# A change to a kernel

A Trainium2 kernel in raw Bass. Each change is traced through the code before it is run; then its result is given, and at the end why.

## The inputs

From the reference program:

~~~python
D_MODEL = 1024
BATCH = 1
SEQ = 512
DEPTH = 1
N_HEADS = 8
HEAD_DIM = 64
ATT_WIDTH = N_HEADS * HEAD_DIM
PATTERNS = ((128, 1), (512, 4), (2048, 16))
SSM_GROUPS = 16
SSM_GROUP_CH = 16
SSM_WIDTH = SSM_GROUPS * SSM_GROUP_CH
SSM_STATE = 64
D_FF = 2048
CONV_W = 3
IN_WIDTH = 3 * ATT_WIDTH + SSM_WIDTH + 2 * D_MODEL
EPS = 1e-6
NEG_INF = -1e30
DEPTH_2 = 2
MIX_WIDTH = D_MODEL
ATTN_HEADS = 8
ATTN_HEAD_DIM = 64
ATTN_DIM = ATTN_HEADS * ATTN_HEAD_DIM
CONV_DIM = D_MODEL // 4
CONV_WIDTH = 3
POOL_WINDOWS = (2, 4, 8, 16)
N_POOL_GROUPS = len(POOL_WINDOWS)
POOL_DIM = D_MODEL // 4
POOL_GD = POOL_DIM // N_POOL_GROUPS
D_FF_2 = 2816
Q_BLOCK = 128
RMS_EPS = 1e-6
SPLIT_SIZES = (ATTN_DIM, ATTN_DIM, ATTN_DIM, CONV_DIM, CONV_DIM, CONV_DIM, POOL_DIM)
IN_PROJ_WIDTH = sum(SPLIT_SIZES)
SPLIT_POINTS = tuple(int(v) for v in np.cumsum(SPLIT_SIZES)[:-1])
_drawn_inputs = setup_inputs
def setup_inputs(seed=0):
    out = dict(first_inputs(seed))
    for name, value in second_inputs(seed + 1).items():
        if name != "x":
            out[name + "_2"] = value
    return out
def setup_inputs(seed=0):
    import zlib
    import numpy as np
    out = dict(_drawn_inputs(seed))
    spreads = {}
    factors = {'g_mix': 8.0,
     'b_gate': 8.0,
     'a_re': 64.0,
     'a_im': 60.408,
     'log_dt': 64.0,
     'b_re': 64.0,
     'b_im': 64.0,
     'c_re': 64.0,
     'c_im': 64.0,
     'b_glu': 8.0,
     'g_ffn': 6.137,
     'b_conv': 8.0}
    for name, (base, spread) in spreads.items():
        noise = np.random.default_rng([zlib.crc32(name.encode()), seed]).standard_normal(out[name].shape)
        drawn = base * np.exp(spread * noise) if base else spread * noise
        out[name] = __import__('jax').numpy.asarray(drawn.astype(out[name].dtype))
    for name, factor in factors.items():
        out[name] = (out[name] * factor).astype(out[name].dtype)
    return out
~~~

## The kernel

This version passes the check below. Parts that the changes do not touch are left out, as marked.

~~~python
from contextlib import ExitStack
import concourse.bass as bass
from concourse import mybir
F32 = mybir.dt.float32
F32R = mybir.dt.float32r
BF16 = mybir.dt.bfloat16
ALU = mybir.AluOpType
ACT = mybir.ActivationFunctionType
P = 128
T = 512
D = 1024
DC = D // P
# ... lines 13 to 15 left out
TB = T // P
# ... lines 17 to 20 left out
STRIDE = 4
CHUNKS = T // STRIDE
HALF1 = 8
HALF2 = 11
RING = HALF2 * P
IN1, MERGE1, OUT1 = 0, 15, 19
FFN1 = 22
FFN1_HALF = HALF1 + DC // 2
LAYER0 = FFN1 + 2 * FFN1_HALF
FIRST_OF_NORM = 1
# ... lines 31 to 35 left out
COLS = {}
# ... lines 37 to 45 left out
TABS = {}
# ... lines 47 to 53 left out
CONV_STEPS = 2
# ... lines 55 to 60 left out
class Steps:
    def __init__(self, eng, sem):
        self.eng, self.sem, self.at, self.calls = eng, sem, 0, 0
    def __call__(self, ins):
        ins.then_inc(self.sem, 1)
        self.at = self.at + 1
        self.calls += 1
        self.eng.wait_ge(self.sem, self.at)
    def enter(self, i, per_turn):
        start = self.at
        self.at = i * per_turn + start
        return start
def program(nc, d):
    ctx = ExitStack()
    with ctx:
        def sb(name, shape, dt=F32):
            return ctx.enter_context(nc.sbuf_tensor(name, shape, dt))
        def sem(name):
            return ctx.enter_context(nc.semaphore(name))
# ... lines 80 to 84 left out
        u_lo = sb("u_lo", [P, DC, T], F32R)
# ... lines 86 to 94 left out
        mod = sb("mod", [P, 48])
        amp = sb("amp", [P, 16])
        c_act = sb("c_act", [P, 8])
# ... lines 98 to 107 left out
        def slot(n, k=1):
            return arena[:, n * T:(n + k) * T]
# ... lines 110 to 112 left out
        sq, x_acc, std, ux = slots(0, 2), slot(2), slot(3), slots(4, 2)
# ... lines 114 to 133 left out
        def in_h(name, at, shape):
            return nc.alloc_sbuf_tensor_at(name, [P] + shape, F32, offset=h_at + at * T * 4)
        C_grown = in_h("C_grown", 0, [2, SSM_TILES, STRIDE + 1, 32])
        K_small = in_h("K_small", 5, [SSM_TILES, P])
        ada_in_h = in_h("ada_in_h", 5, [3, 2 * D])
# ... lines 139 to 142 left out
        ada_late = in_h("ada_late", 17, [2 * D])
        ada_in_u = nc.alloc_sbuf_tensor_at("ada_in_u", [P, 4, 2 * D], F32, offset=u_at)
# ... lines 145 to 147 left out
        within = f_all[:, 6 * T:8 * T].rearrange("p (i n) -> p i n", i=SSM_TILES)
        B_turn = slot(12, 4).rearrange("p (r i n) -> p r i n", r=2, i=SSM_TILES)
        B_grown = slot(8, 4).rearrange("p (r i m c) -> p r i m c", r=2, i=SSM_TILES, m=STRIDE)
# ... lines 151 to 158 stand in the diff
        unit_bank, stat_bank, score, mix, out_bank = banks[0:2], banks[2], banks[3:5], banks[5:7], banks[7]
        z_bank = banks[3:7]
        consts_loaded = sem("consts_loaded")
        x_loaded = sem("x_loaded")
        cols_loaded, masks_loaded = sem("cols_loaded"), sem("masks_loaded")
        ada_loaded = [sem(f"ada_loaded{i}") for i in range(DC)]
# ... lines 165 to 174 left out
        lo_ready = sem("lo_ready")
        unit_done = sem("unit_done")
        taken = [sem(f"taken{i}") for i in range(2)]
# ... lines 178 to 183 stand in the diff
        sq_ready = sem("sq_ready")
        sq_used = sem("sq_used")
        fsq_ready = sem("fsq_ready")
# ... lines 187 to 212 left out
        sig_ready, ym_done, merged_ready, mhi_ready, m_ready = (
            sem(n) for n in ("sig_ready", "ym_done", "merged_ready", "mhi_ready", "m_ready"))
# ... lines 215 to 226 left out
        def col(name, i=0, n=1):
            return cols[:, bass.ds(COLS[name][0] + i, n)]
        def tab(name, a=0, b=None):
            at, n = TABS[name]
            return tabs[:, at + a:at + (n if b is None else b)]
# ... lines 232 to 237 left out
        def ffn2(l, s, half=0):
# ... lines 239 to 247 left out
        def _(sp_eng):
            e = sp_eng
            e.dma_start(cols[:], d["cols"]).then_inc(cols_loaded, 16)
            def load(p, s, src, n):
                if not isinstance(p, int) or p > 0:
                    e.wait_ge(lo_ready, 2 * p + s - 1)
                e.dma_start(raw[:, s, 0:n], src).then_inc(raw_loaded[s], 16)
            def load_pairs(p0, w, first, pairs):
                n = w.shape[2]
                with e.Fori(0, pairs) as i:
                    for s in range(2):
                        load(p0 + i, s, w[bass.ds(first + 2 * i + s, 1), :, :].rearrange("a p n -> p (a n)"), n)
            for k in range(DC):
                e.dma_start(ada_first[k], d["w_ada"][k]).then_inc(ada_loaded[k], 16)
# ... lines 262 to 265 left out
                if k == 5:
                    for s in range(2):
                        load(0, s, d["w_in"][s], D)
# ... lines 269 to 273 left out
            load_pairs(1, d["w_in"], 2, 1)
            for s in range(2):
                e.wait_ge(taken[s], 2)
            for m in range(STRIDE):
# ... lines 278 to 280 left out
                if m == 1:
                    load_pairs(2, d["w_in"], 4, 1)
            load_pairs(3, d["w_in"], 6, 2)
            e.wait_ge(k_taken, 2)
            for m in range(STRIDE):
                at = 32 * (STRIDE - 1 - m)
                e.dma_start(within[32 * m:32 * m + 32, :, at:P], K_small[0:32, :, 0:P - at]).then_inc(within_loaded, 16)
            load_pairs(5, d["w_in"], 10, MERGE1 - 5)
            e.wait_ge(y_taken, 2)
            for n in range(STRIDE):
# ... lines 291 to 311 stand in the diff
                        e.wait_ge(first_done, 2 * (q - 1) + s + 1)
                    else:
                        e.wait_ge(merged_ready, DC)
                    e.dma_start(first_raw[:, s, :], w[first + s]).then_inc(first_loaded[s], 16)
            def turn_heads(l, j):
# ... lines 317 to 319 left out
                    for h in range(2):
                        e.wait_ge(taken[h], mix2(l) + 2 * j + 2)
                for src, out in ((q_st, q_turned), (k_st, k_turned)):
# ... lines 323 to 331 stand in the diff
            for l in range(LAYERS):
                for s in range(2):
                    for half in range(2):
                        n, p0 = 2 * (2 * l + s) + half, ffn2(l, s, half)
                        skip = 1 - half
                        load_pairs(p0 + skip, d["w_gate_up"], 2 * HALF2 * n + 2 * skip, HALF2 - skip)
                        load_pairs(p0 + HALF2, d["w_down2"], DC * n, DC // 2)
# ... lines 339 to 342 left out
                    if s == 0:
                        for n in range(1, MIX2_IN):
                            for h in range(2):
                                load(mix2(l) + n, h, d["w_in2"][2 * MIX2_IN * l + 2 * n + h], D)
                                if h == 0 and n in (2, 4, 6, 8):
                                    turn_heads(l, n // 2 - 1)
                        load_pairs(mix2(l) + MIX2_IN, d["w_out2"], DC * l, 2)
                        e.wait_ge(cat_ready, 4 * l + 4)
                        load_first(FIRST_OF_NORM + 3 * l + 2, d["w_gate_up"], 4 * HALF2 * (2 * l + 1))
                        load_pairs(mix2(l) + MIX2_IN + 2, d["w_out2"], DC * l + 4, DC // 2 - 2)
# ... lines 353 to 361 left out
        def _(e):
# ... lines 363 to 373 left out
            for l in range(LAYERS):
                for s in range(2):
                    for half in range(2):
                        p0, skip = ffn2(l, s, half), 1 - half
# ... lines 378 to 385 left out
        def _(e):
            def unit(p, s, hi, lo, ks, bank=None, first=0, before=None, signal=True, free=1):
                bank = unit_bank[s] if bank is None else bank
# ... lines 389 to 441 left out
            def norm(r):
# ... lines 443 to 448 left out
                token_sums(out_bank, 1, f_sq, 2).then_inc(sums_ready, 1)
# ... lines 450 to 485 left out
            def mixer2(l):
# ... lines 487 to 498 left out
                def head_pair(j):
                    J = HEAD_PAIRS * l + j
# ... lines 501 to 552 left out
                for m in range(2):
                    e.wait_ge(pool_in, 2 * l + m + 1)
                    e.matmul(score[m][:], pool_w[:, m, :], pooled[:, m, :], start=True, stop=True).then_inc(pool_done, 1)
# ... lines 556 to 559 left out
                        e.wait_ge(cat_ready, 4 * l + c - HEAD_PAIRS + 1)
                with e.Fori(0, DC // 2) as i:
                    unit(pm + MIX2_IN + i, 0, from_h, from_h_lo, EIGHT,
# ... lines 563 to 582 stand in the diff
                        e.wait_ge(x_added, c + 1)
# ... lines 584 to 590 stand in the diff
                for m in range(4):
                    t = 4 * n + m
                    mm = e.transpose(bank[:, m * P:(m + 1) * P],
                                     B_grown[:, t // SSM_TILES, t % SSM_TILES, :, :].rearrange("p m c -> p (m c)"),
                                     tab("ident"))
# ... lines 596 to 598 left out
            def inputs():
                e.wait_ge(B_ready, 4)
                e.wait_ge(us_chunked, 16 * 4 * STRIDE)
                for n, bank in enumerate((*score, *mix)):
                    for m in range(4):
                        i = 4 * (n % 2) + m
                        mm = e.matmul(bank[:, m * P:(m + 1) * P], B_turn[:, n // 2, i, :], us_chunk[:, i, :],
                                      start=True, stop=True)
                    mm.then_inc(bu_done, 1)
            def within_stride(n):
# ... lines 609 to 611 left out
                for m in range(4):
                    for part in range(2):
                        mm = e.matmul(stat_bank[0:32, m * P:(m + 1) * P], B_grown[:, part, 4 * n + m, 0, :],
# ... lines 615 to 617 left out
            def outputs(n):
# ... lines 619 to 622 left out
                for m in range(4):
                    i, at = 4 * n + m, m * P
# ... lines 625 to 658 left out
            for j in range(HEAD_PAIRS):
# ... lines 660 to 670 left out
                for n, (p, s) in enumerate(((1, 1), (2, 0), (2, 1), (3, 0))):
# ... lines 672 to 686 left out
            for m in range(2):
                for k in range(2):
                    mm = e.matmul(score[m][:], tab("w_glu", 256 * k + P * m, 256 * k + P * m + P),
                                  gelu_y[:, k, :], start=k == 0, stop=k == 1)
                mm.then_inc(glu_done, 1)
# ... lines 692 to 716 stand in the diff
            e.wait_ge(sq_ready, DC)
            token_sums(out_bank, 1, sq[:, 1, :], 2).then_inc(x1_sums, 1)
            keep_warm(4)
            e.wait_ge(x1_inverse, 1)
            for b in range(TB):
                mm = e.matmul(stat_bank[:, b * P:(b + 1) * P], inv_f[:, b:b + 1].broadcast_to([P, P]), tab("ident"),
# ... lines 723 to 727 left out
            for c in EIGHT:
                e.wait_ge(u1_full, c + 1)
                for s in range(2):
                    mm = e.matmul(score[s][:], first_raw[:, s, c * P:(c + 1) * P], u1[:, c, :], start=c == 0,
# ... lines 732 to 734 left out
            for half in range(2):
                p0 = FFN1 + half * FFN1_HALF
                if half == 0:
                    unit(p0 + 1, 0, from_u, from_u_lo, EIGHT, before=lambda c: e.wait_ge(u_ready, DC + c + 1))
                    in_unit(p0 + 1, 1)
# ... lines 740 to 745 stand in the diff
                for s_ffn in range(2):
                    k_norm = 2 * s_ffn
                    for half in range(2):
# ... lines 749 to 752 left out
                        with e.Fori(2 - 2 * half, HALF2) as i:
# ... lines 754 to 760 left out
        def _(e):
# ... lines 762 to 764 left out
            def refill(p, s, n=D):
# ... lines 766 to 768 left out
                e.activation(w_hi[:, s, 0:n], raw[:, s, 0:n], ACT.Copy).then_inc(hi_ready, 1)
            def square(q, c):
                if c >= 2:
                    e.wait_ge(sq_used, 1 + DC * q + c - 1)
                e.activation(sq[:, c % 2, :], x[:, c, :], ACT.Square).then_inc(sq_ready, 1)
            def token_root(out, src):
                e.activation(out, src, ACT.Sqrt, bias=eps[:], scale=1.0 / D).then_inc(root_ready, 1)
# ... lines 776 to 782 left out
            def norm(r, p, part, g):
# ... lines 784 to 798 left out
                for c in range(DC):
                    e.wait_ge(x_ready, DC * r + c + 1)
                    e.activation(u_all[:, c, :], x[:, c, :], ACT.Identity,
                                 scale=col("norm_g", 2 * r * DC + c)).then_inc(u_full, 1)
                    e.wait_ge(u_full, DC * r + c + 1)
                    e.activation(u_hi[:, c, :], u_all[:, c, :], ACT.Copy).then_inc(uhi_ready, 1)
# ... lines 805 to 810 left out
                e.activation(rstd[:], mix[1][:], ACT.Copy).then_inc(rstd_ready, 1)
            def post_gain(r):
                table, at = (cols, COLS["norm_g"][0]) if r % 3 == 2 else (half_g, 0)
                return lambda c: table[:, bass.ds(at + (2 * r - 1) * DC + c, 1)]
            def root():
                e.activation(std, stat_bank[:], ACT.Sqrt, bias=eps[:], scale=1.0 / D).then_inc(std_ready, 1)
            def shifted(n, shift):
                e.wait_ge(mod_ready, n + 1)
                for c in range(DC):
                    e.wait_ge(ux_ready, DC * n + c + 1)
                    e.activation(u_hi[:, c, :], ux[:, c % 2, :], ACT.Identity,
                                 bias=mod[:, shift + c:shift + c + 1]).then_inc(uhi_ready, 1)
            e.wait_ge(cols_loaded, 16)
            e.activation(c_act[:], col("c", 0, 8), ACT.Silu).then_inc(cact_ready, 1)
            e.activation(co[:, 0, :], col("log_dt", 0, 8), ACT.Exp).then_inc(ssm_act, 1)
            e.wait_ge(ssm_vec, 1)
            e.activation(co[:, 3, :], co[:, 1, :], ACT.Exp)
            e.activation(co[:, 7, :], co[:, 5, :], ACT.Sin)
            e.activation(co[:, 8, :], co[:, 6, :], ACT.Sin).then_inc(ssm_act, 1)
            e.wait_ge(x_loaded, 16)
# ... lines 831 to 844 stand in the diff
                e.activation(slot(12 + n), bank[:], ACT.Copy).then_inc(B_ready, 1)
            for s in range(2):
                refill(IN1 + 1, s)
                e.activation(us[:, s, :].rearrange("p (s k) -> p s k", s=STRIDE),
                             unit_bank[s].rearrange("p (k s) -> p s k", s=STRIDE), ACT.Copy).then_inc(taken[s], 1)
            def stage_q():
                e.activation(q_st, unit_bank[0][:], ACT.Copy, scale=-ATT_SCALE).then_inc(taken[0], 1)
            refill(in_pair(0, 1), 0)
            stage_q()
            def gate(s, g):
                settled()
                e.activation(gates[:, bass.ds(g, 1), :].rearrange("p a t -> p (a t)"), unit_bank[s][:],
                             ACT.Identity, bias=col("b_gate", g)).then_inc(taken[s], 1)
            def take_out(j):
                e.wait_ge(pv_done, j + 1)
                e.activation(h_hi[:, 7 + j, :], out_bank[:], ACT.Copy).then_inc(ohi_ready, 1)
            def heads(j):
# ... lines 862 to 875 left out
                e.activation(k_st, unit_bank[1][:], ACT.Copy).then_inc(taken[1], 1)
                if j:
                    take_out(j - 1)
                else:
                    for n, bank in enumerate((*score, *mix)):
                        e.wait_ge(bu_done, n + 1)
                        e.activation(f[:, n, :], bank[:], ACT.Copy).then_inc(bu_ready, 1)
                refill(in_pair(j, 2), 0)
                e.activation(vT_st, unit_bank[0][:], ACT.Copy).then_inc(taken[0], 1)
                for n, (p, s) in enumerate(((2, 1), (3, 0), (3, 1), (4, 0))):
# ... lines 886 to 894 left out
                    if j == 0 and n < 2:
                        e.wait_ge(k_done, n + 1)
                        e.activation(K_small[0:32, 4 * n:4 * n + 4, :].rearrange("p i n -> p (i n)"),
                                     stat_bank[0:32, :], ACT.Copy).then_inc(k_taken, 1)
                    if last and n in (1, 2):
                        e.wait_ge(y_done, n)
                        e.activation(y_chunk[:, 4 * n - 4:4 * n, :].rearrange("p i k -> p (i k)"), stat_bank[:],
                                     ACT.Copy).then_inc(y_taken, 1)
# ... lines 903 to 910 left out
            refill(MERGE1, 0, 6 * P)
            gate(0, 3 * HEAD_PAIRS + 2)
            for m in range(2):
                e.wait_ge(glu_done, m + 1)
                e.activation(glu_s[:, m, :], score[m][:], ACT.Sigmoid, bias=col("b_glu", m)).then_inc(glu_ready, 1)
            for m in range(2):
                e.wait_ge(yy_ready, m + 1)
                e.activation(h_hi[:, 5 + m, :].rearrange("p (k s) -> p k s", s=STRIDE),
                             ssm_y[:, m, :].rearrange("p (s k) -> p k s", s=STRIDE), ACT.Copy).then_inc(yhi_ready, 1)
            refill(MERGE1, 1, 6 * P)
            gate(1, 3 * HEAD_PAIRS + 3)
            by_branch = gates.rearrange("p (g c) t -> p g c t", g=2)
            def merge(i, n):
                for s in range(2):
                    g = by_branch[:, :, bass.ds(2 * i + s, 1), :].rearrange("p g a t -> p g (a t)")
                    settled()
                    e.activation(g, g, ACT.Sigmoid).then_inc(sig_ready, 1)
                for s in range(2):
                    refill(MERGE1 + i + 1, s, n)
# ... lines 930 to 940 stand in the diff
                        refill(p0 + c // 2 + 1, c % 2)
# ... lines 942 to 948 stand in the diff
            squares_along(0, OUT1, DC - 1)
            e.wait_ge(x1_summed, 1)
            e.activation(root_f, f_sum, ACT.Sqrt, bias=eps[:], scale=1.0 / D).then_inc(x1_root, 1)
            e.wait_ge(mod_ready, 2)
            for c in range(DC):
                e.wait_ge(ux_ready, DC + c + 1)
                e.activation(u1[:, c, :], ux[:, c % 2, :], ACT.Identity,
                             bias=mod[:, 24 + c:25 + c]).then_inc(u1_full, 1)
                e.wait_ge(u1_full, c + 1)
                e.activation(u_hi[:, c, :], u1[:, c, :], ACT.Copy).then_inc(uhi_ready, 1)
                if c == 1:
                    refill(FFN1 + 1, 1)
            e.preload_act_table_set("silu_and_others")
            for half in range(2):
                p0 = FFN1 + half * FFN1_HALF
                def hidden1(i, first=False):
                    banks = score if first else unit_bank
                    if not first:
                        refill(p0 + i + 1, 0)
                    if first:
                        e.wait_ge(first_done, 1)
                    else:
                        e.wait_ge(unit_done, 2 * (p0 + i) + 1)
                    e.wait_ge(prep_ready, 2)
                    e.activation(a_pad[:, 2:T + 2], banks[0][:], ACT.Copy).then_inc(first_taken if first else taken[0], 1)
                    e.wait_ge(conv_ready, HALF1 * half + i + 1)
                    e.activation(ffn_s, ffn_u, ACT.Silu).then_inc(silu_ready, 1)
                    if first:
                        e.wait_ge(first_taken, 2)
                    else:
                        refill(p0 + i + 1, 1)
                        e.wait_ge(taken[1], p0 + i + 2)
                        settled()
                    e.activation(h_hi[:, bass.ds(i, 1), :].rearrange("p a t -> p (a t)"), ffn_h,
                                 ACT.Copy).then_inc(hhi_ready, 1)
# ... lines 984 to 993 left out
            for l in range(LAYERS):
                for s_ffn in range(2):
                    e.preload_act_table_set("silu_and_others")
                    r = 3 * l + 2 * s_ffn + 1
                    for half in range(2):
                        p0 = ffn2(l, s_ffn, half)
                        h0 = 16 + 44 * l + 22 * s_ffn + HALF2 * half
                        def hidden(i, n, ahead=True):
# ... lines 1002 to 1011 left out
                            e.activation(h_hi[:, bass.ds(i, 1), :].rearrange("p a t -> p (a t)"), ffn_h,
                                         ACT.Copy).then_inc(hhi_ready, 1)
# ... lines 1014 to 1032 left out
                    for j in range(HEAD_PAIRS):
                        J = HEAD_PAIRS * l + j
                        def sizes(h):
                            at = 16 * J + 2 * TB * h
# ... lines 1037 to 1041 left out
                        def logs(h):
                            at = 16 * J + 2 * TB * h
                            for n in range(TB):
                                az = softp[:, TB - 1 - n, 0:(n + 1) * P]
                                e.wait_ge(act_step, at + n + 1)
                                e.activation(az, az, ACT.Exp, scale=-1.0).then_inc(act_step, 1)
                            for n in range(TB):
                                az = softp[:, TB - 1 - n, 0:(n + 1) * P]
                                e.wait_ge(act_step, at + TB + n + 1)
# ... lines 1051 to 1072 left out
                        e.activation(h_hi[:, j, :], out_bank[:], ACT.Copy).then_inc(ohi2_ready, 1)
                    for m in range(2):
                        e.wait_ge(conv2_ready, 2 * l + m + 1)
                        e.activation(h_hi[:, 4 + m, :], cx[:, 2 + m, :], ACT.Copy).then_inc(chi_ready, 1)
                    for m in range(2):
                        e.wait_ge(pool_done, 2 * l + m + 1)
                        settled()
                        e.activation(h_hi[:, 6 + m, :], score[m][:], ACT.Identity,
                                     scale=col("pool_scale", 2 * l + m)).then_inc(phi_ready, 1)
# ... lines 1082 to 1085 left out
        def _(e):
# ... lines 1087 to 1092 left out
            def flat(ap):
                return ap.rearrange("p a t -> p (a t)")
# ... lines 1095 to 1170 left out
            def grow(out, n, re, im, conj):
# ... lines 1172 to 1175 left out
                p1, p2 = (arena[:, at * T:at * T + 128 * n].rearrange("p (i m c) -> p i m c", i=SSM_TILES, m=n)
                          for at in (21, 23))
# ... lines 1178 to 1188 left out
            grow(B_grown, STRIDE, b_bar[:, 0, :, :], b_bar[:, 1, :, :], False)
            e.sem_inc(B_padded, 1)
            e.wait_ge(masks_loaded, 16)
# ... lines 1192 to 1206 stand in the diff
                for c in range(DC):
                    if c >= 2:
                        e.wait_ge(u_ready, DC * n + c - 1)
# ... lines 1210 to 1214 left out
            def shift_lo(n, c, shift):
                e.wait_ge(uhi_ready, DC * n + c + 1)
                e.scalar_tensor_tensor(u_lo[:, c, :], ux[:, c % 2, :], mod[:, shift + c:shift + c + 1],
# ... lines 1218 to 1273 left out
            def split_out(j):
                e.wait_ge(ohi_ready, j + 1)
                e.tensor_tensor(h_lo[:, j, :], out_bank[:], as32(h_hi[:, 7 + j, :]), ALU.subtract).then_inc(o_taken, 1)
            def heads(j):
# ... lines 1278 to 1291 left out
                def take_probs(n):
# ... lines 1293 to 1296 left out
                    e.tensor_copy(pT(h, b).rearrange("p i t -> p (i t)"), mix[h][:, 0:(b + 1) * P]).then_inc(
# ... lines 1298 to 1306 left out
                e.tensor_copy(v_nat.rearrange("p i d -> p (i d)"), out_bank[:]).then_inc(v_ready, 1)
# ... lines 1308 to 1323 left out
            for m in range(2):
                e.scalar_tensor_tensor(ssm_y[:, m, :], us[:, m, :], col("d_skip", m), y_raw[:, m, :], ALU.mult,
# ... lines 1326 to 1337 left out
            for i in range(DC // 2):
                for s in range(2):
                    p, c = MERGE1 + i, 2 * i + s
                    g_att = flat(gates[:, bass.ds(c, 1), :])
# ... lines 1342 to 1372 stand in the diff
            e.tensor_reduce(f_sum, out_bank[:, 0:2 * TB].rearrange("p (b n) -> p b n", n=2),
                            mybir.AxisListType.X, ALU.add).then_inc(x1_summed, 1)
            e.wait_ge(x1_root, 1)
            e.reciprocal(inv_f, root_f).then_inc(x1_inverse, 1)
            e.wait_ge(x1_spread, 1)
            for c in range(DC):
                if c >= 2:
                    e.wait_ge(u1_full, c - 1)
                e.scalar_tensor_tensor(ux[:, c % 2, :], x[:, c, :], amp[:, 8 + c:9 + c], stat_bank[:], ALU.mult,
                                       ALU.mult).then_inc(ux_ready, 1)
            for c in range(DC):
                e.wait_ge(uhi_ready, DC + c + 1)
                e.tensor_tensor(u_lo[:, c, :], u1[:, c, :], as32(u_hi[:, c, :]), ALU.subtract).then_inc(u_ready, 1)
            step(e.memset(a_pad[:, 0:2], 0.0))
            e.sem_inc(prep_ready, 1)
            for half in range(2):
                p0 = FFN1 + half * FFN1_HALF
                def hidden1(i, first=False):
                    c = HALF1 * half + i
                    if first:
                        e.wait_ge(first_taken, 1)
                    else:
                        e.wait_ge(taken[0], p0 + i + 2)
                        settled()
                    step(e.tensor_scalar(ffn_u, a_pad[:, 2:T + 2], col("w_conv", c), col("b_conv", c),
                                         ALU.mult, ALU.add))
                    step(e.scalar_tensor_tensor(ffn_u, a_pad[:, 1:T + 1], col("w_conv", 16 + c), ffn_u,
                                                ALU.mult, ALU.add))
                    e.scalar_tensor_tensor(ffn_u, a_pad[:, 0:T], col("w_conv", 32 + c), ffn_u,
                                           ALU.mult, ALU.add).then_inc(conv_ready, 1)
                    e.wait_ge(silu_ready, c + 1)
                    if first:
                        e.wait_ge(first_done, 2)
                        e.tensor_tensor(ffn_h, score[1][:], ffn_s, ALU.mult).then_inc(first_taken, 1)
                    else:
                        e.wait_ge(unit_done, 2 * (p0 + i) + 2)
                        e.tensor_tensor(ffn_h, unit_bank[1][:], ffn_s, ALU.mult).then_inc(taken[1], 1)
                    e.wait_ge(hhi_ready, c + 1)
                    e.tensor_tensor(flat(h_lo[:, bass.ds(i, 1), :]), ffn_h, as32(flat(h_hi[:, bass.ds(i, 1), :])),
# ... lines 1412 to 1424 stand in the diff
                if ahead:
                    e.memset(gf_acc, 0.0)
                if crossed:
                    e.memset(cross_acc, 0.0)
                start, calls = step.at, step.calls
                def row(ap, c):
                    return flat(ap[:, bass.ds(c, 1), :])
# ... lines 1432 to 1434 left out
                def add_cross(p, s, c):
                    e.wait_ge(taken[s], p + 2)
                    settled()
                    step(e.scalar_tensor_tensor(cross, row(x, c), g(c), row(f, c), ALU.mult, ALU.mult))
# ... lines 1439 to 1500 left out
            def take_new(p, s, c):
                settled()
                e.tensor_copy(flat(f[:, bass.ds(c, 1), :]), unit_bank[s][:]).then_inc(taken[s], 1)
# ... lines 1504 to 1506 left out
            def post_gain(r):
                table, at = (cols, COLS["norm_g"][0]) if r % 3 == 2 else (half_g, 0)
# ... lines 1509 to 1520 left out
            for l in range(LAYERS):
# ... lines 1522 to 1526 left out
                for s_ffn in range(2):
                    r = 3 * l + 2 * s_ffn + 1
                    for half in range(2):
                        p0 = ffn2(l, s_ffn, half)
                        h0 = 16 + 44 * l + 22 * s_ffn + HALF2 * half
                        def hidden(i, first=False):
                            p, banks = p0 + i, score if first else unit_bank
                            done, at = (first_done, 2 * (FIRST_OF_NORM + r - 1)) if first else (unit_done, 2 * p)
                            e.wait_ge(done, at + 1)
                            g = e.tensor_tensor(ffn_g, banks[0][:], rstd[:], ALU.mult)
                            g.then_inc(first_taken if first else taken[0], 1)
                            e.wait_ge(done, at + 2)
# ... lines 1539 to 1547 left out
                            e.tensor_tensor(flat(h_lo[:, bass.ds(i, 1), :]), ffn_h,
                                            as32(flat(h_hi[:, bass.ds(i, 1), :])), ALU.subtract).then_inc(h_ready, 1)
# ... lines 1550 to 1596 left out
                    def split_out(j):
                        e.wait_ge(ohi2_ready, HEAD_PAIRS * l + j + 1)
                        e.tensor_tensor(h_lo[:, j, :], out_bank[:], as32(h_hi[:, j, :]), ALU.subtract).then_inc(o2_taken, 1)
                    def head_pair(j):
                        J = HEAD_PAIRS * l + j
# ... lines 1602 to 1640 left out
                        e.tensor_copy(v_nat.rearrange("p i d -> p (i d)"), out_bank[:]).then_inc(v2_ready, 1)
# ... lines 1642 to 1661 left out
                    e.tensor_tensor(k_st, score[1][:], rstd[:], ALU.mult).then_inc(first_taken, 1)
# ... lines 1663 to 1683 left out
def _layout(a):
# ... lines 1685 to 1691 left out
    row, colm = np.arange(P)[:, None], np.arange(P)[None, :]
# ... lines 1693 to 1730 left out
    out["w_merge"] = np.concatenate([_tiles(lead["w_proj_ssm"]), _tiles(lead["w_proj_att"])], axis=2)
    out["w_out"] = _tiles(lead["w_out"])
    up = _tiles(lead["w_up"]).reshape(2, 16, P, D)
# ... lines 1734 to 1763 left out
~~~

## The check

Each version is built for the chip and then run in the instruction-level simulator with its race detector on. The run must end, and the outputs must be finite and agree with the reference within bounds. A version can fail by a data race, a semaphore race, a deadlock, NaN or inf, wrong values, a read of memory that it has not written, or a refusal by the build. The simulator fills memory that was never written with NaN and refuses most reads of bytes that still belong to an earlier tile.

## Change 1, to the kernel above

~~~diff
--- before.py
+++ after.py
@@ -151,8 +151,10 @@
         b_bar = slot(25)[:, 0:2 * SSM_TILES * SSM_CH].rearrange("p (r i c) -> p r i c", r=2, i=SSM_TILES)
         ada_in_f = f.rearrange("p (n c) t -> p n (c t)", c=4)
         ada_first = [ada_in_u[:, n, :] for n in range(4)] + [ada_in_h[:, n, :] for n in range(3)] + [slot(12, 4)]
-        ada_rest = [ada_in_f[:, 0, :], ada_in_f[:, 1, :], ada_late[:]]
-        ada_row = [slot(20), slot(21), slot(20)]
+        ada_gate = f.rearrange("p (n c) t -> p n (c t)", c=2)
+        ada_shift = [ada_late[:], ada_in_f[:, 0, :], ada_in_f[:, 1, :]]
+        ada_row = slot(20)
+        gate_sum, shift_sum, gate2_sum = slot(20, 2), slot(18, 4), slot(24, 2)
         x_sq = slots(0, 8)
         banks = [ctx.enter_context(nc.psum_tensor(n, [P, T], F32)) for n in
                  ("unit_bank0", "unit_bank1", "stat_bank", "score0", "score1", "mix0", "mix1", "out_bank")]
@@ -178,6 +180,7 @@
         cact_ready = sem("cact_ready")
         ada_used = sem("ada_used")
         row_ready, mod_turned = sem("row_ready"), sem("mod_turned")
+        ada_added = sem("ada_added")
         x_squared, x_added = sem("x_squared"), sem("x_added")
         mod_ready = sem("mod_ready")
         prep_ready = sem("prep_ready")
@@ -291,21 +294,32 @@
                 for q in range(4):
                     e.dma_start(by_step(y_raw[32 * q:32 * q + 32], n),
                                 head_of(y_chunk[32 * n:32 * n + 32], q)).then_inc(y_loaded, 16)
-            def load_ada(n):
-                if n >= 3:
-                    e.wait_ge(ada_used, DC + n - 2)
-                else:
+            def load_ada_gate(k, loaded):
+                if k >= 4:
+                    e.wait_ge(ada_added, loaded + 2 * (k - 3))
+                row = k if loaded == 0 else DC + 3 * k + 2
+                e.dma_start(ada_gate[:, k % 4, :], d["w_ada_rows"][row]).then_inc(ada_loaded[k], 16)
+            def load_ada_shift(k):
+                if k == 1 or k == 2:
+                    e.wait_ge(ada_added, 2 * DC)
+                if k >= 3:
+                    e.wait_ge(ada_added, 2 * DC + 4 * (k - 2))
+                for h in range(2):
+                    e.dma_start(ada_shift[k % 3][:, h * D:(h + 1) * D], d["w_ada_rows"][DC + 3 * k + h]).then_inc(
+                        ada_loaded[k], 16)
+            for c in range(DC):
+                load(MERGE1 + c // 2, c % 2, d["w_merge"][c], 6 * P)
+                if c == 0:
                     e.wait_ge(y_ready, 2)
-                k = n % DC
-                for h, a in enumerate((DC + 3 * k + 1, DC + 3 * k + 2) if n >= DC else (k, DC + 3 * k)):
-                    e.dma_start(ada_rest[n % 3][:, h * D:(h + 1) * D], d["w_ada_rows"][a]).then_inc(ada_loaded[k], 16)
-            for u in range(2 * DC):
-                w, p = (d["w_merge"], MERGE1) if u < DC else (d["w_out"], OUT1)
-                load(p + u % DC // 2, u % 2, w[u % DC], w.shape[2])
-                if u == 0:
-                    load_ada(0)
-                if u < 2 * DC - 1:
-                    load_ada(u + 1)
+                    load_ada_gate(0, 0)
+                if c < DC - 1:
+                    load_ada_gate(c + 1, 0)
+            for c in range(DC):
+                load(OUT1 + c // 2, c % 2, d["w_out"][c], D)
+                if c == 0:
+                    load_ada_shift(0)
+                if c < DC - 1:
+                    load_ada_shift(c + 1)
             def load_first(q, w, first):
                 for s in range(2):
                     if q:
@@ -323,9 +337,17 @@
                     for h in range(2):
                         e.dma_start(out[HD * h:HD * h + HD, :], src[HD - HD * h:P - HD * h, :]).then_inc(qk_turned, 16)
             load_first(0, d["w_up"], 0)
+            e.wait_ge(ada_added, 6 * DC)
+            for k in range(4):
+                load_ada_gate(k, 6 * DC)
             for half in range(2):
-                skip = 1 - half
-                load_pairs(FFN1 + half * FFN1_HALF + skip, d["w_up"], 2 * (HALF1 * half + skip), HALF1 - skip)
+                if half == 0:
+                    load_pairs(FFN1 + 1, d["w_up"], 2, 5)
+                    for k in range(4, DC):
+                        load_ada_gate(k, 6 * DC)
+                    load_pairs(FFN1 + 6, d["w_up"], 12, HALF1 - 6)
+                else:
+                    load_pairs(FFN1 + FFN1_HALF, d["w_up"], 2 * HALF1, HALF1)
                 load_pairs(FFN1 + half * FFN1_HALF + HALF1, d["w_down"], DC * half, DC // 2)
                 if half == 0:
                     load_first(FIRST_OF_NORM, d["w_gate_up"], 0)
@@ -563,20 +585,26 @@
                          before=cat_chunk)
                     unit(pm + MIX2_IN + i, 1, from_h, from_h_lo, EIGHT)
                 norm(3 * l + 2)
-            def ada_part(m, k, src, bank):
-                e.wait_ge(ada_loaded[k], 16 + 32 * m)
+            def ada_part(k, src, bank):
+                e.wait_ge(ada_loaded[k], 16)
                 for q in range(4):
                     mm = e.matmul(bank[32 * q:32 * q + 32, :], c_act[:, k:k + 1].broadcast_to([P, 32]),
                                   src[:, q * T:(q + 1) * T], start=k == 0, stop=k == DC - 1)
                 mm.then_inc(ada_used, 1)
-            def turn_ada(m, bank):
-                e.wait_ge(row_ready, m + 1)
+            def turn_ada(bank):
+                e.wait_ge(row_ready, 1)
                 for b in range(TB):
-                    mm = e.transpose(bank[:, b * P:(b + 1) * P], ada_row[m][:, b * P:(b + 1) * P], tab("ident"))
+                    mm = e.transpose(bank[:, b * P:(b + 1) * P], ada_row[:, b * P:(b + 1) * P], tab("ident"))
+                mm.then_inc(mod_turned, 1)
+            def reduce_ada(added, src, n):
+                e.wait_ge(ada_added, added)
+                for c in range(n):
+                    mm = e.matmul(out_bank[:, 16 + c:17 + c], src[:, c * P:(c + 1) * P], tab("ones", 0, 1), start=True,
+                                  stop=True)
                 mm.then_inc(mod_turned, 1)
             e.wait_ge(cact_ready, 1)
             for k in EIGHT:
-                ada_part(0, k, ada_first[k], out_bank)
+                ada_part(k, ada_first[k], out_bank)
                 if k in (2, 3):
                     e.wait_ge(masks_loaded, 16)
                     for c in (2 * k - 4, 2 * k - 3):
@@ -584,7 +612,7 @@
                         mm = e.matmul(stat_bank[:], tab("ones"), x_sq[:, 2 * c, :], start=c == 0, stop=c == 3)
                     if k == 3:
                         mm.then_inc(sq_used, 1)
-            turn_ada(0, score[0])
+            turn_ada(score[0])
             e.wait_ge(row_ready, 1)
             e.wait_ge(B_padded, 1)
             for n, bank in enumerate((score[1], mix[0], mix[1], out_bank)):
@@ -692,25 +720,18 @@
             in_unit(in_pair(HEAD_PAIRS, 1), 1)
             e.wait_ge(y_split, 2)
             e.wait_ge(o_taken, HEAD_PAIRS + 1)
-            def ada_rest_part(n):
-                ada_part(1 + n // DC, n % DC, ada_rest[n % 3], mix[n // DC])
             for c in EIGHT:
                 p, s = MERGE1 + c // 2, c % 2
                 unit(p, s, lambda k: h_hi[:, 5 + k, :], lambda k: h_lo[:, 4 + k, :], range(2),
                      bank=score[s], signal="first")
                 unit(p, s, lambda k: h_hi[:, 7 + k, :], lambda k: h_lo[:, k, :], range(4), first=2,
                      signal="last")
-                ada_rest_part(c)
             for c in EIGHT:
                 unit(OUT1 + c // 2, c % 2, from_u, from_u_lo, EIGHT,
                      before=(lambda k: e.wait_ge(m_ready, k + 1)) if c == 0 else None)
                 if c == 0:
-                    turn_ada(1, out_bank)
-                if c == 0:
-                    ada_rest_part(DC)
-                if c < DC - 1:
-                    ada_rest_part(DC + 1 + c)
-            turn_ada(2, mix[0])
+                    reduce_ada(2 * DC, gate_sum, DC)
+            reduce_ada(6 * DC, shift_sum, 2 * DC)
             e.wait_ge(sq_used, 1 + DC - 1)
             token_sums(out_bank, 0, x_acc, 2)
             keep_warm(3)
@@ -740,6 +761,8 @@
                 with e.Fori(2 - 2 * half, HALF1) as i:
                     in_unit(p0 + i, 0)
                     in_unit(p0 + i, 1)
+                if half == 0:
+                    reduce_ada(8 * DC, gate2_sum, DC)
                 down(p0 + HALF1, HALF1 * half, HALF1)
             norm(0)
             for l in range(LAYERS):
@@ -831,14 +854,14 @@
             e.wait_ge(prep_ready, 1)
             for c in range(DC):
                 e.activation(x_sq[:, c, :], x[:, c, :], ACT.Square).then_inc(x_squared, 1)
-            def take_row(m, bank):
-                e.wait_ge(ada_used, DC * (m + 1))
-                e.activation(ada_row[m], bank[:], ACT.Copy).then_inc(row_ready, 1)
+            def take_row():
+                e.wait_ge(ada_used, DC)
+                e.activation(ada_row, out_bank[:], ACT.Copy).then_inc(row_ready, 1)
             e.wait_ge(sq_used, 1)
             root()
             for s in range(2):
                 refill(0, s)
-            take_row(0, out_bank)
+            take_row()
             shifted(0, 0)
             for n, bank in enumerate((score[1], mix[0], mix[1], out_bank)):
                 e.wait_ge(B_turned, n + 1)
@@ -930,11 +953,10 @@
                     e.wait_ge(merged_ready, 2 * i + s + 1)
                     settled()
                     e.activation(u_hi[:, bass.ds(2 * i + s, 1), :].rearrange("p a t -> p (a t)"),
-                                 slot(22 + s), ACT.Copy).then_inc(mhi_ready, 1)
+                                 out_bank[:], ACT.Copy).then_inc(mhi_ready, 1)
             with e.Fori(0, DC // 2 - 1) as i:
                 merge(i, 6 * P)
             merge(DC // 2 - 1, D)
-            take_row(1, mix[0])
             def squares_along(q, p0, refills):
                 for c in range(DC):
                     if c < refills:
@@ -942,7 +964,6 @@
                     if c:
                         e.wait_ge(taken[(c - 1) % 2], p0 + (c - 1) // 2 + 2)
                         square(q, c - 1)
-                take_row(2, mix[1])
                 e.wait_ge(taken[1], p0 + DC // 2 + 1)
                 square(q, DC - 1)
             e.preload_act_table_set("sqrt_and_others")
@@ -1192,15 +1213,26 @@
             e.tensor_scalar(mask_b[:], tab("strict"), 1e30, -1e30, ALU.mult, ALU.add)
             def by_row(ap):
                 return ap.rearrange("p (q b) -> p q b", b=TB)
-            def take_mod(m, bank):
+            def add_ada(k, loaded, added, src, halves, total):
+                e.wait_ge(ada_loaded[k], loaded)
+                if k:
+                    e.wait_ge(ada_added, added + len(halves) * k)
+                for q, bank in enumerate(halves):
+                    w = src[:, q * T:(q + 1) * T]
+                    out = total[:, q * T:(q + 1) * T] if k == DC - 1 else bank[:]
+                    if k:
+                        e.scalar_tensor_tensor(out, w, c_act[:, k:k + 1], bank[:], ALU.mult, ALU.add).then_inc(ada_added, 1)
+                    else:
+                        e.tensor_scalar(out, w, c_act[:, 0:1], None, ALU.mult).then_inc(ada_added, 1)
+            def take_reduced(m, at, n):
                 e.wait_ge(mod_turned, m + 1)
-                step(e.tensor_tensor(by_row(mod[:, 16 * m:16 * m + 16]),
-                                     bank.rearrange("p (b q r) -> p q b r", b=TB, q=4)[:, :, :, 0],
-                                     by_row(col("b_ada", 16 * m, 16)), ALU.add))
+                step(e.tensor_tensor(mod[:, at:at + n], out_bank[:, 16:16 + n], col("b_ada", at, n), ALU.add))
             def amplify(n, g_name, scale):
                 step(e.scalar_tensor_tensor(amp[:, 8 * n:8 * n + 8], mod[:, scale:scale + 8], 1.0,
                                             col(g_name, 0, 8), ALU.add, ALU.mult))
-            take_mod(0, score[0])
+            e.wait_ge(mod_turned, 1)
+            step(e.tensor_tensor(by_row(mod[:, 0:16]), score[0].rearrange("p (b q r) -> p q b r", b=TB, q=4)[:, :, :, 0],
+                                 by_row(col("b_ada", 0, 16)), ALU.add))
             amplify(0, "g_mix", 8)
             e.sem_inc(mod_ready, 1)
             def modulate(n, shift):
@@ -1342,31 +1374,34 @@
                     g_ssm = flat(gates[:, bass.ds(c + DC, 1), :])
                     e.wait_ge(sig_ready, c + 1)
                     e.wait_ge(unit_done, 2 * p + s + 1)
-                    step(e.tensor_tensor(slot(24), score[s][:], g_ssm, ALU.mult))
+                    step(e.tensor_tensor(stat_bank[:], score[s][:], g_ssm, ALU.mult))
                     e.tensor_tensor(slot(25), unit_bank[s][:], g_att, ALU.mult).then_inc(taken[s], 1)
                     e.wait_ge(taken[s], p + 2)
-                    e.tensor_tensor(slot(22 + s), slot(24), slot(25), ALU.add).then_inc(merged_ready, 1)
+                    e.tensor_tensor(out_bank[:], stat_bank[:], slot(25), ALU.add).then_inc(merged_ready, 1)
                     e.wait_ge(mhi_ready, c + 1)
-                    e.tensor_tensor(flat(u_lo[:, bass.ds(c, 1), :]), slot(22 + s),
+                    e.tensor_tensor(flat(u_lo[:, bass.ds(c, 1), :]), out_bank[:],
                                     as32(flat(u_hi[:, bass.ds(c, 1), :])), ALU.subtract).then_inc(m_ready, 1)
-            take_mod(1, out_bank)
+                    add_ada(c, 32, 0, ada_gate[:, c % 4, :], mix, gate_sum)
+            take_reduced(1, 16, DC)
             def take_update(p, s, c, gate):
                 xc = flat(x[:, bass.ds(c, 1), :])
                 e.wait_ge(unit_done, 2 * p + s + 1)
                 e.scalar_tensor_tensor(xc, unit_bank[s][:], mod[:, bass.ds(gate + c, 1)], xc, ALU.mult,
                                        ALU.add).then_inc(taken[s], 1)
-            step(e.memset(x_acc, 0.0))
+            step(e.memset(stat_bank[:], 0.0))
             for k in range(DC):
+                add_ada(k, 64, 2 * DC, ada_shift[k % 3], (*score, *mix), shift_sum)
                 take_update(OUT1 + k // 2, k % 2, k, 16)
                 if k:
                     e.wait_ge(sq_ready, k)
-                    step(e.tensor_tensor(x_acc, x_acc, sq[:, (k - 1) % 2, :], ALU.add))
+                    step(e.tensor_tensor(x_acc if k == DC - 1 else stat_bank[:], stat_bank[:], sq[:, (k - 1) % 2, :],
+                                         ALU.add))
                     e.sem_inc(sq_used, 1)
             def gated_update(p0, gate):
                 with e.Fori(0, DC // 2) as i:
                     for s in range(2):
                         take_update(p0 + i, s, 2 * i + s, gate)
-            take_mod(2, mix[0])
+            take_reduced(2, 24, 2 * DC)
             amplify(1, "g_ffn", 32)
             e.sem_inc(mod_ready, 1)
             e.wait_ge(x1_sums, 1)
@@ -1412,13 +1447,18 @@
                                     ALU.subtract).then_inc(h_ready, 1)
                 if half == 0:
                     hidden1(0, True)
-                skip = 1 - half
-                with e.Fori(skip, HALF1) as i:
-                    start = step.enter(i - skip if skip else i, CONV_STEPS)
-                    hidden1(i)
-                step.at = start + (HALF1 - skip) * CONV_STEPS
                 if half == 0:
+                    for i in range(1, HALF1):
+                        add_ada(i - 1, 80, 6 * DC, ada_gate[:, (i - 1) % 4, :], mix, gate2_sum)
+                        hidden1(i)
+                    add_ada(DC - 1, 80, 6 * DC, ada_gate[:, 3, :], mix, gate2_sum)
+                    take_reduced(3, 40, DC)
                     gated_update(p0 + HALF1, 40)
+                else:
+                    with e.Fori(0, HALF1) as i:
+                        start = step.enter(i, CONV_STEPS)
+                        hidden1(i)
+                    step.at = start + HALF1 * CONV_STEPS
             def norm(r, p, take, part, g, update):
                 ahead, crossed, late = r < NORMS - 1, 0 < r < NORMS - 1, r % 3 == 2
                 e.memset(f_acc, 0.0)
~~~

### Trace

1. Hunks in the diff's order.
   - Aliases: `ada_gate` (four 2T rows of `f`), `ada_shift`, `ada_row = slot(20)`, `gate_sum` slots 20-21, `shift_sum` 18-21, `gate2_sum` 24-25.
   - New semaphore `ada_added`.
   - SP: `load_ada_gate`, `load_ada_shift`, split loops, and gate rows reloaded inside FFN1.
   - PE: `ada_part` only for the first part; `reduce_ada` writes `out_bank[:, 16:16+n]`; a third reduce comes in FFN1 half 0.
   - ACT: `take_row` only once; the merge copy reads `out_bank`.
   - DVE: `add_ada`, `take_reduced`, merge temporaries in `stat_bank` and `out_bank`, square sums in `stat_bank`, FFN1 half 0 unrolled.

2. Do the rows match the columns of `mod`? The old pairs were (k, DC+3k) for 16..31 and (DC+3k+1, DC+3k+2) for 32..47. The new gate takes row k for 16..23, shift takes DC+3k and +1 for 24..39, and gate2 takes DC+3k+2 for 40..47. `take_reduced` uses 16/8, 24/16 and 40/8. These agree.

3. Does the reduction give the right layout? `e.matmul(out_bank[:, 16 + c:17 + c], src[:, c * P:(c + 1) * P], tab("ones", 0, 1)...)` sums 128 partitions and puts element 128c+p at partition p, column c. Each matmul is a group of one, so clearing written-bits in the bank costs nothing. Closed.

4. `ada_loaded[k]`: 16 first, 32 after the gate, 64 after two shift halves, 80 after gate2. The waits are 16, 32, 64, 80. Can a later load feed an earlier wait? Gate 7 waits `ada_added` >= 8, so adds 0..3 have passed before shift 0 is issued. Shifts 1 and 2 wait for 16, and gate2 waits for 48 (16 + 8*4). Each wait needs exactly its own loads.

5. Buffer reuse. Gate k=4 waits for 2, which is add 0; gate 7 waits for 8, add 3. Shift 3 waits 16+4=20, add 0; shift 7 waits 36, add 4, whose row `ada_shift[1]` it replaces. Gate2 k=4 waits 50 and k=7 waits 56. `ada_shift[1]` and `[2]` overlap the gate rows, but both wait for 16. All closed by these values.

6. Deadlock in FFN1? SP issues pairs FFN1+1..FFN1+5, then gate2 row 4 waits for 50, reached by the add before `hidden1(1)`. Row 7 needs 56, the add before `hidden1(4)`, which needs only pair FFN1+4. The add before `hidden1(5)` needs row 4, issued after pair FFN1+5, whose load follows the splitting of pair FFN1+4. No cycle shows.

7. DVE operands. The Trainium skill's PSUM page allows at most one tensor input from PSUM per VectorE instruction. `tensor_tensor(stat_bank[:], score[s][:], g_ssm)` has one; `tensor_tensor(out_bank[:], stat_bank[:], slot(25))` has one; `scalar_tensor_tensor(out, w, c_act, bank[:])` has one. Outputs are fp32. Legal.

8. Merge single buffering: is `out_bank` overwritten while ACT reads it? DVE waits `mhi_ready` c+1 before its subtraction, and the next write comes after that wait. `o_taken` and the last attention reads come before. The DVE read of `out_bank` in the subtraction precedes `add_ada` c, and PE's first reduce waits for 16, reached after the eighth add. Closed.

9. Partials. In the merge the gate partials sit in `mix`, where PE no longer writes. In OUT1 the shift partials sit in `score` and `mix`; the merge reads of `score` precede on DVE, with the `taken` and `step` waits. The last add writes `shift_sum`, overlapping `gate_sum`; DVE has by then waited for `mod_turned` 2, so PE's read of `gate_sum` is over. Other tenants of slots 18, 19, 24 and 25 are in lines left out.

10. Square sums: the k=7 add writes `x_acc` from `stat_bank`, and `sq_used` becomes 1+7 = 8. PE waits `1 + DC - 1` = 8 before reading `x_acc`. The data itself is ordered.

11. What protects DVE's reads of `out_bank` from PE's next write there? After reduce 1, PE's next write is reduce 2, whose operands need 48. DVE runs `take_reduced(1, ...)` with its `step` before any shift add, so this is ordered. After reduce 3, the next printed `out_bank` write comes in `norm(0)`, behind `gated_update` progress.

12. After reduce 2 PE does this:
   `reduce_ada(6 * DC, shift_sum, 2 * DC)`
   `e.wait_ge(sq_used, 1 + DC - 1)`
   `token_sums(out_bank, 0, x_acc, 2)`
   On DVE the last trip k=7 does `add_ada` (`ada_added` 48), `take_update`, the `x_acc` add, and `e.sem_inc(sq_used, 1)` giving 8. Only then come `take_reduced(2, 24, 2 * DC)`, the wait for `mod_turned` 3, and the read of `out_bank[:, 16:32]`.

13. Does 8 on `sq_used` cover that read? No; it is raised before it. Once reduce 2 is finished and `sq_used` is 8, PE may enter `token_sums` at once, while DVE is released by `mod_turned` 3 at the same moment. Nothing printed makes PE wait for the read to end; the `mod_ready` increment after `amplify` is not waited on here. The columns differ, with the token sums in the first eight, but the bank and all four quadrants are the same.

14. In the old code that read was `take_mod(2, mix[0])`, a different bank from `out_bank`, so the pair could not meet. The Trainium skill's PSUM page states that a TensorE write and a VectorE access on one bank and quadrant collide even at disjoint columns, and that guarding must go by bank. The move into `out_bank` creates exactly this pair.

15. Could `token_sums` hold a wait inside? Its body is left out, but it is called at several points with bank, column and source, and the callers place the waits around it. `keep_warm` is left out too and decides nothing here.

16. Weighing: rows, counts, reuse of rows and the reductions hold. The unordered pair is PE's `token_sums` into `out_bank` against DVE's `take_reduced(2)` read of the same bank, released together after `mod_turned` 3. Values would likely stay right since the columns are disjoint, so the first failure expected is a report of a PSUM bank conflict from the race detector.

Verdict before the run: it fails with a data race (chance of passing: 25 in 100).

### Result

The version deadlocked.

~~~text
DeadlockException: Deadlock detected!
simulate(): machine quiescent with 45 timeline(s) still parked — deadlock:
  core 0 I-10839: parked on SemWait { wait: SyncWait { sync_type: semaphore, id: 200, ant_name: Some("mhi_ready"), wait_mode: sem_ge_imm, wait_value: Some(8), wait_reg: None }, receive_overhead_ns: 7 }
  core 0 I-1268: parked on SemWait { wait: SyncWait { sync_type: semaphore, id: 134, ant_name: Some("hi_ready"), wait_mode: sem_ge_reg, wait_value: None, wait_reg: Some("Pool_tmp_1265") }, receive_overhead_ns: 35 }
  core 0 I-233: parked on SemWait { wait: SyncWait { sync_type: semaphore, id: 143, ant_name: Some("ada_added"), wait_mode: sem_ge_imm, wait_value: Some(16), wait_reg: None }, receive_overhead_ns: 0 }
  core 0 I-3062: parked on SemWait { wait: SyncWait { sync_type: semaphore, id: 201, ant_name: Some("m_ready"), wait_mode: sem_ge_imm, wait_value: Some(8), wait_reg: None }, receive_overhead_ns: 29 }
[cut]
~~~

## Trying a fix

No trace step found this. I-233 fits SP in `load_ada_shift(1)`, waiting for `ada_added` 16. The new loop issues that before `load(OUT1, 1)`. ACT's last `merge` must refill that unit before its copies, so `mhi_ready` never reaches 8; DVE's `add_ada(7)` follows that wait, so 16 never comes. PE's `m_ready` 8 stalls too. Shift c must follow load c.

The same slip stands ahead: SP waits for 48 before loading `FFN1 + 1`. ACT refills (FFN1 + 1, 0) before `square(0, 5)`, while DVE needs `sq_ready` 6 before its last shift add makes 48. That pair must precede the wait.

Steps 12 to 16 also leave `take_reduced(2, 24, 2 * DC)` unordered with `token_sums` in `out_bank`; `mod_ready` 2, raised after the read, orders them.

~~~diff
--- before.py
+++ after.py
@@ -317,8 +317,5 @@
             for c in range(DC):
                 load(OUT1 + c // 2, c % 2, d["w_out"][c], D)
-                if c == 0:
-                    load_ada_shift(0)
-                if c < DC - 1:
-                    load_ada_shift(c + 1)
+                load_ada_shift(c)
             def load_first(q, w, first):
                 for s in range(2):
@@ -338,10 +335,11 @@
                         e.dma_start(out[HD * h:HD * h + HD, :], src[HD - HD * h:P - HD * h, :]).then_inc(qk_turned, 16)
             load_first(0, d["w_up"], 0)
-            e.wait_ge(ada_added, 6 * DC)
-            for k in range(4):
-                load_ada_gate(k, 6 * DC)
             for half in range(2):
                 if half == 0:
-                    load_pairs(FFN1 + 1, d["w_up"], 2, 5)
+                    load_pairs(FFN1 + 1, d["w_up"], 2, 1)
+                    e.wait_ge(ada_added, 6 * DC)
+                    for k in range(4):
+                        load_ada_gate(k, 6 * DC)
+                    load_pairs(FFN1 + 2, d["w_up"], 4, 4)
                     for k in range(4, DC):
                         load_ada_gate(k, 6 * DC)
@@ -733,4 +731,5 @@
                     reduce_ada(2 * DC, gate_sum, DC)
             reduce_ada(6 * DC, shift_sum, 2 * DC)
+            e.wait_ge(mod_ready, 2)
             e.wait_ge(sq_used, 1 + DC - 1)
             token_sums(out_bank, 0, x_acc, 2)
~~~

Both OUT1 units now load before any wait for 16, and the FFN1 + 1 pair loads before the wait for 48. Shift k then waits only for adds up to k - 3, and gate row 7 for add 3, so no cycle remains in the printed order. DVE raises `mod_ready` to 2 without needing the token sums. The remaining risk is another tenant of slots 18 to 25, `f` or the `mix` banks in left-out lines; a pass is somewhat likelier than not. Chance of passing: 62 in 100.

The patched version passed the check.

The run confirms that all three hunks together pass in the simulator (the patched version was not run on a chip). No run tried a hunk alone, so the second cycle and the `out_bank` order are argued, not proven. "before its copies" is too wide: the s = 1 refill follows the s = 0 copy. "Shift c must follow load c" and "That pair must precede the wait" are stricter than the cycles ask: only shift 1 has to follow the load of (`OUT1`, 1), and only the load of (`FFN1 + 1`, 0) has to precede the wait for 48, since ACT refills (`FFN1 + 1`, 1) after `mod_ready` 2. The patch cures the deadlock; `token_sums` loses its overlap with `take_reduced` and `amplify`. By the printed waits, moving `add_ada` above DVE's `mhi_ready` wait would also break the first cycle.

## Why change 1 failed

The rule comes from the code: each engine's stream halts at its wait, so every load behind a parked wait on SP is held too. Before the change, from the fourth row load on, the waits that the row loads put ahead of these loads were on PE's `ada_used`, and neither `OUT1` s = 1 nor pair `FFN1 + 1` stood behind a count that DVE reached only through later ACT refills. The cycle is real, and a chip would hang too.

The trace in hindsight. Steps 4 and 5 checked which adds each load wait needs and what rows it protects, then wrote "All closed by these values". Neither asked what SP could not load while parked. Step 8 used the `mhi_ready` wait only against overwriting.

Step 6 searched for a cycle only from SP's issue of the FFN1 pairs onward and skipped the wait for 48 ahead of them. Following SP's printed order against ACT's refills shows both cycles.

The `out_bank` finding of steps 12 to 14 stands by the printed waits, but the first run deadlocked before reaching it, and the patched version orders the pair, so no run has shown the report. Step 16 ranked it first although the deadlock comes earlier on every schedule.

To carry over. When a wait on a consumer's counter is put into a load queue, list the loads queued behind it and check that nothing needed to reach that count, prefetch refills included, depends on one of them.
